# A change to a kernel

A Trainium2 kernel in raw Bass. Each change is traced through the code before it is run; then its result is given, and at the end why.

## The inputs

From the reference program:

~~~python
D_MODEL = 1024
BATCH = 1
SEQ = 1024
DEPTH = 2
CHUNK = 64
Q_BLOCK = 128
HEAD_DIM = 64
ROT_DIM = HEAD_DIM // 4
ROPE_THETA = 500000.0
EPS = 1e-6
N_FOX_HEADS = 8
N_DSA_HEADS = 8
N_IDX_HEADS = 8
IDX_DIM = 64
TOPK_MAX = 256
FOX_W = N_FOX_HEADS * HEAD_DIM
DSA_W = N_DSA_HEADS * HEAD_DIM
EVEN_SIZES = (FOX_W, FOX_W, FOX_W, N_FOX_HEADS,
              DSA_W, HEAD_DIM, HEAD_DIM,
              N_IDX_HEADS * IDX_DIM, IDX_DIM, N_IDX_HEADS)
EVEN_IN = FOX_W * 3 + N_FOX_HEADS + DSA_W + 2 * HEAD_DIM + N_IDX_HEADS * IDX_DIM + IDX_DIM + N_IDX_HEADS
EVEN_MIX = FOX_W + DSA_W
N_SWA_HEADS = 16
N_SWA_KV = 2
WINDOW = 128
WINDOW_CHUNKS = WINDOW // CHUNK
ODD_SIZES = (N_SWA_HEADS * HEAD_DIM, N_SWA_KV * HEAD_DIM, N_SWA_KV * HEAD_DIM)
ODD_IN = N_SWA_HEADS * HEAD_DIM + 2 * N_SWA_KV * HEAD_DIM
ODD_MIX = N_SWA_HEADS * HEAD_DIM
D_FF = 2816
CONV_W = 3
N_EVEN = (DEPTH + 1) // 2
N_ODD = DEPTH // 2
kernel_name = 'hybrid_fox_dsa_swa_convffn'
F32 = jnp.float32
def setup_inputs(seed: int = 0) -> dict:
    key = jax.random.key(seed)
    ks = jax.random.split(key, 16)
    n = jax.random.normal
    x = n(ks[0], (BATCH, SEQ, D_MODEL), F32)
    positions = (jax.random.randint(ks[1], (BATCH, 1), 0, 4096)
                 + jnp.arange(SEQ)[None, :]).astype(jnp.int32)
    norm_gains = 1.0 + 0.05 * n(ks[2], (DEPTH, 4, D_MODEL), F32)
    even_w_in = n(ks[3], (N_EVEN, D_MODEL, EVEN_IN), F32) * D_MODEL ** -0.5
    even_b_forget = 3.0 + 0.5 * n(ks[4], (N_EVEN, N_FOX_HEADS), F32)
    even_w_out = n(ks[5], (N_EVEN, EVEN_MIX, D_MODEL), F32) * EVEN_MIX ** -0.5
    odd_w_qkv = n(ks[6], (N_ODD, D_MODEL, ODD_IN), F32) * D_MODEL ** -0.5
    odd_sinks = 0.5 * n(ks[7], (N_ODD, N_SWA_HEADS), F32)
    odd_w_out = n(ks[8], (N_ODD, ODD_MIX, D_MODEL), F32) * ODD_MIX ** -0.5
    ffn_w_in = n(ks[9], (DEPTH, D_MODEL, 2 * D_FF), F32) * D_MODEL ** -0.5
    ffn_conv_w = n(ks[10], (DEPTH, CONV_W, 2 * D_FF), F32) * CONV_W ** -0.5
    ffn_conv_b = 0.01 * n(ks[11], (DEPTH, 2 * D_FF), F32)
    ffn_w_out = n(ks[12], (DEPTH, D_FF, D_MODEL), F32) * D_FF ** -0.5
    return {'x': x, 'positions': positions, 'norm_gains': norm_gains,
            'even_w_in': even_w_in, 'even_b_forget': even_b_forget, 'even_w_out': even_w_out,
            'odd_w_qkv': odd_w_qkv, 'odd_sinks': odd_sinks, 'odd_w_out': odd_w_out,
            'ffn_w_in': ffn_w_in, 'ffn_conv_w': ffn_conv_w, 'ffn_conv_b': ffn_conv_b,
            'ffn_w_out': ffn_w_out}
def setup_inputs(seed=0):
    import zlib
    import numpy as np
    out = dict(_drawn_inputs(seed))
    spreads = {}
    factors = {'odd_sinks': 8.0, 'ffn_conv_b': 4.343}
    for name, (base, spread) in spreads.items():
        noise = np.random.default_rng([zlib.crc32(name.encode()), seed]).standard_normal(out[name].shape)
        drawn = base * np.exp(spread * noise) if base else spread * noise
        out[name] = __import__('jax').numpy.asarray(drawn.astype(out[name].dtype))
    for name, factor in factors.items():
        out[name] = (out[name] * factor).astype(out[name].dtype)
    return out
~~~

## The kernel

This version passes the check below. Parts that the changes do not touch are left out, as marked.

~~~python
from contextlib import ExitStack
from itertools import accumulate
import numpy as np
import concourse.bass as bass
from concourse import mybir
F32 = mybir.dt.float32
F32R = mybir.dt.float32r
BF16 = mybir.dt.bfloat16
I32 = mybir.dt.int32
U32 = mybir.dt.uint32
ALU = mybir.AluOpType
ACT = mybir.ActivationFunctionType
AX = mybir.AxisListType
P = 128
T = 1024
D = 1024
KT = D // P
TB = T // P
HALF = 512
HD = 64
# ... lines 21 to 25 left out
NH = 8
# ... lines 27 to 34 left out
K_FREQ, K_EPS, K_ONE, K_NROW, K_BIT, K_END = 768, 769, 770, 771, 780, 812
# ... lines 36 to 42 left out
    kk = np.arange(2 * P)[None, :] // CHUNK - 2
# ... lines 44 to 56 left out
class Stage:
    used = []
    def __init__(self, nc, name):
        self.nc, self.name, self.ctx = nc, name, ExitStack()
# ... lines 61 to 66 left out
    def ps(self, name, shape):
        return self.ctx.enter_context(self.nc.psum_tensor(f"{self.name}_{name}", shape, F32))
    def sem(self, name):
        Stage.used.append(self.nc.alloc_semaphore(f"{self.name}_{name}"))
        return Stage.used[-1]
# ... lines 72 to 76 left out
class Halves:
    def __init__(self, hi, lo):
        self.hi, self.lo = hi, lo
# ... lines 80 to 82 left out
def three_passes(pe, outs, w_hi, w_lo, x_hi, x_lo, first, last, onto=False):
# ... lines 84 to 104 left out
def in_order(text):
    return [(w.rstrip("0123456789"), int(w[len(w.rstrip("0123456789")):])) for w in text.split()]
# ... lines 107 to 113 left out
class FrontWeights:
# ... lines 115 to 118 left out
    def __init__(self, st, w):
        self.raw = [st.sb(f"raw{s}", [P, KT, P], side="right") for s in range(2)]
        self.w_hi, self.w_lo = st.sb("w_hi", [P, 4, KT, P], F32R, side="right"), st.sb("w_lo", [P, 4, KT, P], F32R, side="right")
        self.prod = [st.ps(f"prod{s}", [P, T]) for s in range(2)]
        self.w_in = [st.sem(f"w_in{s}") for s in range(2)]
        self.hi_done, self.lo_done, self.prod_done = st.sem("hi_done"), st.sem("lo_done"), st.sem("prod_done")
        self.turns_in = st.sem("turns_in")
        self.w = w.rearrange("(k p) c -> p k c", p=P)
# ... lines 127 to 139 left out
        for c, width, to in self.pieces(n):
# ... lines 141 to 146 left out
    def lo(self, pool, n):
        pool.wait_ge(self.hi_done, n + 1)
        for k in range(0, KT, 2):
            lo = pool.tensor_tensor(self.w_lo[:, n % 4, k:k + 2], self.raw[n % 2][:, k:k + 2], self.w_hi[:, n % 4, k:k + 2].bitcast(F32), ALU.subtract)
# ... lines 151 to 156 left out
def setup_stage(nc, block, g, x, positions, norm_gains, conv_w, conv_b, b_forget, consts, gain, act, fw):
    with Stage(nc, "setup") as st:
# ... lines 159 to 167 left out
        ps = [st.ps(f"ps{i}", [P, KT, P]) for i in range(2)]
        pt = fw.prod[1][:, HALF:T]
        const_in, x_in, small_in, pos_in = st.sem("const_in"), [st.sem(f"x_in{b}") for b in range(TB)], st.sem("small_in"), st.sem("pos_in")
# ... lines 171 to 260 left out
        def _(dve):
            steps = [0]
# ... lines 263 to 266 left out
            def angles():
# ... lines 268 to 275 left out
                c2 = float(np.float32(np.round((two_pi - c1) * 2 ** 21) / 2 ** 21))
                c3 = two_pi - c1 - c2
                src = ang
                for c in (c1, c2, c3):
                    link(dve.scalar_tensor_tensor(out=red[:], in0=kturn[:], scalar=float(-c), in1=src[:],
                                                  op0=ALU.mult, op1=ALU.add))
                    src = red
# ... lines 283 to 321 left out
def even_front_stage(nc, block, g, fw, act, fqk, dq, fv, kk, dv, iw, isc, packs, select, rounds, pre, heads):
    N_KEY, N_MISC, N_IQ, N_FQK, N_DQ, N_FV = fw.N_KEY, fw.N_MISC, fw.N_IQ, fw.N_FQK, fw.N_DQ, fw.N_FV
    ROPED = [N_KEY] + [N_IQ + i for i in range(4)] + [N_DQ + i for i in range(4)]
    BLOCKS = range(2, TB)
    NB = len(BLOCKS)
    steps = [(h, b) for h in range(NH) for b in BLOCKS]
# ... lines 328 to 344 left out
    with Stage(nc, "front") as st:
# ... lines 346 to 356 left out
        H = [slice(h * HALF, (h + 1) * HALF) for h in range(2)]
# ... lines 358 to 492 left out
        def _(pool):
# ... lines 494 to 536 left out
            for c in range(0, T, T // 4):
                w = slice(c, c + T // 4)
                lo = pool.tensor_tensor(pre.k_lo[1][own, w], heads[1][2][own, w], pre.k_hi[1][own, w].bitcast(F32), ALU.subtract)
# ... lines 540 to 703 left out
    pre.hi_done, pre.lo_done, pre.bias_in, pre.fv_done, pre.fv_taken = pre_hi, pre_lo, pre_bias, fv_done, fv_taken
FIRST_ROPED = 13
SIGNS_BY_TILE = (0, 2, 4, 6, 8, 10, 12, 14, 16, 18, 20)
EARLY_ROUNDS = 26
KB = 1024
class OddFront:
    N_KEY, N_Q, N_V, N_ALL = 0, 1, 9, 10
    ROPED = list(range(9))
    COLUMN = [C_OK] + [C_OQ + P * i for i in range(8)] + [C_OV]
# ... lines 713 to 719 left out
    def __init__(self, nc, g, st, base, act, new_act, w, sinks, early, w_mix, mix_rows, x_src, x_mid, gains, ps, stats, x_in, x_out, gain_in,
                 sq1, iv1, sq2, iv2, mixed, summed, h_ready):
        self.nc, self.g, self.act, self.new_act = nc, g, act, new_act
        self.w, self.sinks, self.w_mix, self.mix_rows = w, sinks, w_mix, mix_rows
        self.x_src, self.x_mid, self.gains, self.ps = x_src, x_mid, gains, ps
        self.x_in, self.x_out, self.gain_in = x_in, x_out, gain_in
        self.sq1, self.iv1, self.sq2, self.iv2 = sq1, iv1, sq2, iv2
        self.mixed, self.summed, self.h_ready = mixed, summed, h_ready
        def at(nm, shape, dt, offset):
            return nc.alloc_sbuf_tensor_at(f"odd_{nm}", shape, dt, offset=offset)
        K = base
        self.mhi = [at(f"mhi{k}", [P, D], F32R, K + 4 * KB * k) for k in range(KT)]
        self.mraw = [at(f"mraw{k}", [P, D], F32, K + 32 * KB + 4 * KB * k) for k in range(KT)]
        self.mlo = [at(f"mlo{k}", [P, D], F32R, K + 32 * KB + 4 * KB * k) for k in range(KT)]
        W = K + 64 * KB
        self.raw = [at(f"raw{i}", [P, KT, P], F32, W + 4 * KB * (2 + i)) for i in range(2)]
# ... lines 736 to 743 left out
        self.o_lo = at("o_lo", [P, KT, P], F32R, W + 16 * KB)
# ... lines 745 to 769 left out
        self.w_in, self.sink_in = [st.sem(f"w_in{s}") for s in range(2)], st.sem("sink_in")
# ... lines 771 to 775 left out
        self.S_ready, self.mx_ready, self.nb_ready, self.arg_ready, self.exp_done, self.es_done = (
            st.sem(x) for x in ("S_ready", "mx_ready", "nb_ready", "arg_ready", "exp_done", "es_done"))
# ... lines 778 to 780 left out
        self.o_turned, self.o_hi_done, self.o_lo_done = st.sem("o_turned"), st.sem("o_hi_done"), st.sem("o_lo_done")
# ... lines 782 to 979 left out
    def gpsimd(self, pool):
# ... lines 981 to 988 left out
        for k in range(1, KT, 2):
            pool.wait_ge(self.m_hi, k + 1)
            for c in range(0, D, D // 4):
                w = slice(c, c + D // 4)
                lo = pool.tensor_tensor(self.mlo[k][:, w], self.mraw[k][:, w], self.mhi[k][:, w].bitcast(F32), ALU.subtract)
# ... lines 994 to 1013 left out
    def tensor(self, pe):
        N_KEY, N_V, N_Q, N_ALL, NG = self.N_KEY, self.N_V, self.N_Q, self.N_ALL, self.NG
        act, ident = self.act, self.g.const[:, K_ID:K_ID + P]
        H = [slice(h * HALF, (h + 1) * HALF) for h in range(2)]
# ... lines 1018 to 1256 left out
class Selection:
    ROUNDS = 31
    ORDER = (7, 2, 6, 3, 5, 4)
    BLOCKS = range(2, TB)
    BY_SIGN = (7, 6, 5)
    BY_COUNT = (4, 2, 3)
    def __init__(self, st, g, isc):
        nb = TB - 2
        self.g, self.isc, self.nb, self.n = g, isc, nb, 0
        self.rank = self.eq = None
        self.junk = [st.sb(f"junk{i}", [P, w], BF16, side="right") for i, w in enumerate((T, WIDTH[4]))]
        self.cnt, self.need, self.sgn, self.ok = (st.sb(x, [P, nb], side="right") for x in ("cnt", "need", "sgn", "ok"))
        self.need_early, self.minus = (st.sb(x, [P, nb], side="right") for x in ("need_early", "minus"))
        self.cand, self.upd = (st.sb(x, [P, nb], U32, side="right") for x in ("cand", "upd"))
        self.done, self.minus_ready, self.signed = st.sem("select_step"), st.sem("minus_ready"), st.sem("signed")
# ... lines 1272 to 1427 left out
class EarlyHeads:
    def __init__(self, nc, k_at, q_at, bias_at):
        def at(nm, shape, dt, offset):
            return nc.alloc_sbuf_tensor_at(f"pre_{nm}", shape, dt, offset=offset)
        self.k_hi = [at(f"k_hi{i}", [P, T], F32R, k_at + 4 * KB * i) for i in range(2)]
        self.k_lo = [at(f"k_lo{i}", [P, T], F32R, k_at + 4 * KB * (2 + i)) for i in range(2)]
        self.q = [at(f"q{i}", [P, T], F32R, q_at + 4 * KB * i) for i in range(2)]
        self.negc = [at(f"negc{i}", [P, T], F32, bias_at + 4 * KB * i) for i in range(2)]
# ... lines 1436 to 1442 stand in the diff
    last = [j - 1 for j in first[1:]] + [NPARTS - 1]
    RING, TURNS, AHEAD, EXP_AHEAD, NP, ROWS, GRP = 4, 2, 6, 4, 6, 8, 4
    BEHIND, PT = 2, 4
    HEADS = len(heads)
    FOX_PARTS = first[TB * NH]
# ... lines 1448 to 1451 left out
    with Stage(nc, "mix") as st:
# ... lines 1453 to 1461 left out
        assert nc.sbuf_base <= pre.bias_at
        k_lo.append(nc.alloc_sbuf_tensor_at("mix_k_lo2", [P, T], F32R, offset=spare[0]))
        select.rank, select.eq = (nc.alloc_sbuf_tensor_at(f"mix_{x}", [P, T], F32, offset=at) for x, at in zip(("rank", "eq"), spare[1:]))
        S_ready, S_taken, exp_done, T_ready = (st.sem(x) for x in ("S_ready", "S_taken", "exp_done", "T_ready"))
        copied_act, copied_dve, summed, rs_ready, O_taken = (st.sem(x) for x in ("copied_act", "copied_dve", "summed", "rs_ready", "O_taken"))
        hi_packed, lo_packed, key_hi, key_lo, k_hi_packed, k_lo_packed = (
# ... lines 1468 to 1473 stand in the diff
        work = [0] + list(accumulate(select.chore_work(i, rounds) for i in range(chores)))
        due = [sum(w * spare_time[-1] < work[-1] * t for w in work[:-1]) for t in spare_time]
        for b in range(2, TB):
            at = first[TB * NH + b] - 1
# ... lines 1478 to 1483 left out
        def pack_head_hi(act, h, what):
            x, r, k = heads[h]
            own, other = halves(r)
            if what == "own":
                act.wait_ge(S_ready, last[TB * (h - 1) - 1] + 1)
                act.activation(k_hi[h % 2][own, :], k[own, :], ACT.Copy).then_inc(k_hi_packed, 1)
            elif what == "other":
                act.activation(k_hi[h % 2][other, :], k[own, :], ACT.Copy).then_inc(k_hi_packed, 1)
# ... lines 1492 to 1496 left out
        def pack_head_lo(engine, h):
# ... lines 1498 to 1500 left out
            if h < NH:
                engine.wait_ge(k_hi_packed, 2 * (h - 2) + 1)
                own, other = halves(r)
                for i, to in enumerate((own, other)):
                    for c in range(0, T, T // 4):
                        w = slice(c, c + T // 4)
                        lo = engine.tensor_tensor(k_lo[h % 2][to, w], k[own, w], k_hi[h % 2][own, w].bitcast(F32), ALU.subtract)
# ... lines 1508 to 1528 left out
        def _(sp):
            sp.wait_ge(pre.fv_done, TB)
            for h in range(1, NH):
# ... lines 1532 to 1537 stand in the diff
            pool.wait_ge(pre.lo_done, 5)
            pool.wait_ge(first_other, 1)
            for c in range(0, T, T // 4):
                w = slice(c, c + T // 4)
                lo = pool.tensor_tensor(k_lo[1][other, w], heads[1][2][own, w], k_hi[1][own, w].bitcast(F32), ALU.subtract)
            lo.then_inc(first_other, 1)
            for h in range(2, HEADS):
                pack_head_lo(pool, h)
                if h == KEYS_AFTER:
                    pool.wait_ge(key_hi, 2)
                    for r in range(2):
                        pool.tensor_tensor(k_lo[2][HD * r:HD * r + HD, :], dsa_keys, k_hi[2][HD:P, :].bitcast(F32), ALU.subtract).then_inc(key_lo, 1)
# ... lines 1550 to 1605 left out
        def _(act):
# ... lines 1607 to 1611 left out
            def copy(j):
# ... lines 1613 to 1616 left out
                act.activation(pT[:, j % PT, 0:e - c], TR[j % TURNS][:, 0:e - c], ACT.Copy).then_inc(copied_act, 1)
            done = 0
            for j in range(NPARTS):
                if j == 2:
                    own, other = halves(1)
                    act.activation(k_hi[1][other, :], heads[1][2][own, :], ACT.Copy).then_inc(first_other, 1)
# ... lines 1623 to 1628 left out
                while done < N and first[done] <= j + EXP_AHEAD:
                    exp(done)
# ... lines 1631 to 1636 stand in the diff
                n, c, e = parts[j]
                i = j - first[n]
                dve.wait_ge(S_ready, j + 1)
                if n >= NP and i == 0:
                    dve.wait_ge(T_ready, last[n - NP] + 1)
                if fox(n) and n % TB == 0 and n:
                    dve.wait_ge(negc_in[steps[n]["h"] % 2], 16 * ((steps[n]["h"] + 1) // 2))
                if i:
                    dve.wait_ge(S_taken, j)
                elif TB * NH + 2 <= n < TB * NH + TB:
                    select.settle(dve)
                dve.tensor_tensor_reduce(prob[:, n % NP, c:e], S[j % RING][:, 0:e - c], bias(n, c, e), -0.125,
                                         low[:, n % ROWS, i - 1:i] if i else BIG, ALU.add, ALU.min,
                                         low[:, n % ROWS, i:i + 1]).then_inc(S_taken, 1)
# ... lines 1651 to 1656 left out
            def normalise(grp):
# ... lines 1658 to 1663 left out
                dve.tensor_tensor(x["o"][:, x["b"]:x["b"] + GRP, x["col"]:x["col"] + HD], sums[:, :, 0:HD],
                                  inv.to_broadcast([P, GRP, HD]), ALU.mult).then_inc(O_taken, 1)
            dve.wait_ge(pre.bias_in, 16)
# ... lines 1667 to 1679 left out
def act_halves(nc, name, offset):
    act = Halves(*([nc.alloc_sbuf_tensor_at(f"{name}_{p}{h}", [P, KT, HALF], F32R, offset=offset + 32 * KB * h + 16 * KB * i)
# ... lines 1682 to 1688 stand in the diff
    NP = 7 * NS
    A11, S2, S1, S3, A12, S4, A22 = range(7)
    DT = FT // 2
# ... lines 1692 to 1700 stand in the diff
        t = nc.alloc_sbuf_tensor_at(f"{name}_{nm}", shape, dt, offset=offset)
        size = int(np.prod(shape[1:])) * (2 if dt == BF16 else 4)
        ends[0] = max(ends[0], offset + size)
        return t
    if odd_mixer:
        G, SMALL, RING, Y, RAW = base, base + 90 * KB, base + 90 * KB + 512, base + 114 * KB + 512, base + 122 * KB + 512
        odd_input, act = act, act_halves(nc, "odd_act", base + 130 * KB + 512)
    else:
        RING, RAW, Y, G = base, base + 24 * KB, base + 32 * KB, base + 40 * KB
        SMALL = base + 128 * KB
# ... lines 1711 to 1726 left out
    s_hi = [at(f"s_hi{i}", [P, QUARTER, P], F32R, a) for i, a in enumerate(w_slots)]
    s_lo = [at(f"s_lo{i}", [P, QUARTER, P], F32R, a + 2 * KB) for i, a in enumerate(w_slots)]
    w_sum = [at(f"w_sum{i}", [P, QUARTER, P], F32, G + 64 * KB + 2 * KB * i) for i in range(2)]
    up = {x: at(f"up_{x}", [P, T], F32, G + 68 * KB + 4 * KB * i) for i, x in enumerate("gv")}
    merged = at("merged", [P, HALF], F32, G + 76 * KB)
    gate_out = at("gate_out", [P, T], F32, G + 78 * KB)
    ss1, std1, inv1, ss2, std2, inv2 = (at(n, [P, 2 * TB], F32, SMALL + 64 * i)
# ... lines 1734 to 1739 stand in the diff
            self.x = [at(f"x{i}{nm}", [P, D], F32, ring + 4 * KB * i) for i in range(2)]
            self.junk = at(f"junk{nm}", [P, D], BF16, ring + 8 * KB)
            self.h = [at(f"h{i}{nm}", [P, D], F32, th + 4 * KB * i) for i in range(2)]
    R = HALF_OF
    n_mid = Norm("m", G + 64 * KB, G + 72 * KB, Y)
    n_out = Norm("o", G + 22 * KB, G + 30 * KB, RAW)
# ... lines 1746 to 1756 left out
    s4_lo, s4_hi = (at(f"s4_{x}", [P, DT, HALF], F32R, G + a * KB) for a, x in ((0, "lo"), (44, "hi")))
    wt = at("wt", [P, DT, HALF], F32, R)
    c2 = at("c2", [P, TB // 2, D], F32, R + 32 * KB)
    c11 = at("c11", [P, TB // 2, HALF], F32, Y)
    raw_up = [at(f"raw{i}", [P, KT, P], F32, RAW + 4 * KB * i) for i in range(2)]
# ... lines 1762 to 1770 stand in the diff
    off = {"g": 0, "v": FT}
    tapw = lambda x, t, i: g.conv[:, (layer * 3 + t) * 2 * FT + off[x] + i:(layer * 3 + t) * 2 * FT + off[x] + i + 1]
    biasw = lambda x, i: g.conv[:, 6 * 2 * FT + layer * 2 * FT + off[x] + i:6 * 2 * FT + layer * 2 * FT + off[x] + i + 1]
    rows_of = lambda t: t.rearrange("(b p) d -> b p d", p=P)
    ident = g.const[:, K_ID:K_ID + P]
    with Stage(nc, name) as st:
        st.sb("arena", [P, (194 * KB + 512 if odd_mixer else 129 * KB) // 4])
        raw_in = [st.sem(f"raw_in{i}") for i in range(2 if odd_mixer else 4)]
        gain_in = [st.sem(f"gain_in{i}") for i in range(2)]
        x_in, x_out = [st.sem(f"x_in{i}") for i in range(2)], [st.sem(f"x_out{i}") for i in range(2)]
        if not odd_mixer:
            mhi_done, mlo_done, rt1, rt2 = st.sem("mhi_done"), st.sem("mlo_done"), st.sem("rt1"), st.sem("rt2")
            o_turned, o_hi, o_lo = st.sem("o_turned"), st.sem("o_hi"), st.sem("o_lo")
# ... lines 1784 to 1806 left out
        out_sq1, out_rt1, out_iv1, out_mixed, out_summed = (st.sem(f"out_{x}") for x in ("sq1", "rt1", "iv1", "mixed", "summed"))
        out_sq2, out_rt2, out_iv2, out_h, out_turned, out_hi, out_lo = (st.sem(f"out_{x}") for x in ("sq2", "rt2", "iv2", "h", "turned", "hi", "lo"))
# ... lines 1809 to 1816 stand in the diff
        if ahead:
            next_in, next_hi, next_lo = [st.sem(f"next_in{i}") for i in range(2)], st.sem("next_hi"), st.sem("next_lo")
# ... lines 1819 to 1825 stand in the diff
        def out_bank(p, b):
            return ps_bank(out_bank_index(p, b))
# ... lines 1828 to 1861 left out
        for q in range(-1, steps_of(P3)):
            early = {P7: "t3", P6: "t2", P4: "t4", P5: "t1"}.get((q + 1) // DT)
# ... lines 1864 to 1868 left out
        BY_POOL = 3
        def out_bank_index(p, b):
# ... lines 1871 to 1876 stand in the diff
            eng.wait_ge(odd.h_lo_done, 2 * TB) if odd else eng.wait_ge(lo_done, TB)
        def bank_index(m):
# ... lines 1879 to 1884 left out
        def weight_of(r, q):
            raw = raw_pair[raw_set(r)]
            return {A11: raw["g"][:, 0:QUARTER, :], A12: raw["g"][:, QUARTER:KT, :], S4: raw["g"][:, QUARTER:KT, :],
                    S3: raw["v"][:, 0:QUARTER, :], A22: raw["v"][:, QUARTER:KT, :], S1: w_sum[0][:], S2: w_sum[1][:]}[q]
        with nc.Block() as block:
            @block.sync
            def _(sp):
                def load_gains(i, norm, first, second):
                    sp.dma_start(norm.g1[:], first.partition_broadcast(P)).then_inc(gain_in[i], 16)
# ... lines 1894 to 1907 stand in the diff
                    elif odd:
                        sp.wait_ge(odd.O_taken, odd.NG)
                    else:
                        sp.wait_ge(mlo_done, 5 + u)
                    i, x = u // 2, "gv"[u % 2]
                    sp.dma_start(raw_up[u % 2][:], wi[:, :, (off[x] + i) * P:(off[x] + i + 1) * P]).then_inc(raw_in[u % 2], 16)
# ... lines 1914 to 1935 left out
                def load_wt(j):
# ... lines 1937 to 1940 left out
                    sp.dma_start(wt[:, j, :], wo[(DT + j) * P:(DT + j + 1) * P, H[1]]).then_inc(wt_in[j % 4], 16)
                def load_quarter(i):
# ... lines 1943 to 1953 left out
                    sems, u = (gated_in, NEAR.index(i)) if x < 2 else (far_in, i - 2 * DT)
                    if u >= 4:
# ... lines 1956 to 1966 stand in the diff
                    sp.wait_ge(o_turned, TB)
                    load_gains(0, n_mid, gains[0], gains[1])
# ... lines 1969 to 2029 left out
            def _(sc):
# ... lines 2031 to 2094 left out
                def part_square(b):
                    sc.wait_ge(o11_done, b + 1)
                    sc.activation(n_out.junk[:, H[0]], c11[:, b, :], ACT.Square, accum_out=ss1[:, b:b + 1]).then_inc(part_sq, 1)
                    sc.wait_ge(part_sq, b + 1)
                def out_first(b):
# ... lines 2100 to 2102 left out
                    if b < TB // 2:
                        sc.wait_ge(o21_done, b + 1)
                        sc.wait_ge(o22_done, b + 1)
                        src, shift = c2[:, b, :], g.const[:, K_EPS:K_EPS + 1]
                    else:
                        sc.wait_ge(o12_done, b - TB // 2 + 1)
                        sc.wait_ge(part_ready, 1)
                        src, shift = out_bank(P3, b - TB // 2), std1[:, b - TB // 2:b - TB // 2 + 1]
                    sc.activation(n_out.junk[:] if b < TB // 2 else n_out.junk[:, H[0]], src, ACT.Square, accum_out=ss1[:, n:n + 1]).then_inc(out_sq1, 1)
                    sc.wait_ge(out_sq1, b + 1)
# ... lines 2113 to 2120 stand in the diff
                    sc.wait_ge(out_sq2, b + 1)
                    sc.activation(std2[:, n:n + 1], ss2[:, n:n + 1], ACT.Sqrt, bias=g.const[:, K_EPS:K_EPS + 1],
                                  scale=1.0 / D).then_inc(out_rt2, 1)
                def out_split(b):
                    if not onward:
                        return
                    for i in range(2 * b, 2 * b + 2):
                        sc.wait_ge(out_turned, i + 1)
                        k = 4 * (i % 2)
                        sc.activation(act.block(act.hi, b)[:, k:k + 4, :], turn_bank(i).rearrange("p (k c) -> p k c", k=4), ACT.Copy).then_inc(out_hi, 1)
                def mix_and_norms():
                    for what, i in FIRST_STEPS:
# ... lines 2133 to 2141 stand in the diff
                        if b in (2, 3):
                            split_h(b - 2, ps[2 + b % 2])
                        first(b, ps[b % 2])
                        if b >= 3:
                            split_h(b - 1, ps[2 + (b - 1) % 2])
# ... lines 2147 to 2152 left out
                def tap_last(x, i):
                    if i < PLAIN:
                        u = 2 * i + "gv".index(x)
                        sc.wait_ge(tile_done, u + 1)
                        src = ps[u % 4]
                    else:
                        for part in (c11_done, c12_done) if x == "g" else (c21_done, c22_done):
                            sc.wait_ge(part, i - PLAIN + 1)
                        src = up[x]
# ... lines 2162 to 2242 left out
                for what, b in LAST_STEPS:
# ... lines 2244 to 2252 left out
                        out_split(b)
                    elif what == "next" and ahead:
# ... lines 2255 to 2262 stand in the diff
                    pool.wait_ge(whi_done, u + 1)
                    pool.tensor_tensor(wlo[u % 3][:], raw_up[u % 2][:], whi[u % 3][:].bitcast(F32), ALU.subtract).then_inc(up_lo, 1)
# ... lines 2265 to 2275 left out
                for i in range(2):
                    pool.wait_ge(x_out[i], 16 * TB // 2)
# ... lines 2278 to 2293 left out
                for i in range(2 if ahead else 0):
                    pool.wait_ge(next_hi, i + 1)
                    for k in range(0, KT, 2):
                        lo = pool.tensor_tensor(next_w[1][i][:, k:k + 2], next_raw[i][:, k:k + 2], next_w[0][i][:, k:k + 2].bitcast(F32), ALU.subtract)
                    lo.then_inc(next_lo, 1)
            @block.tensor
            def _(pe):
# ... lines 2301 to 2370 left out
                def out_turn(b):
# ... lines 2372 to 2374 left out
                    for i in range(2 * b, 2 * b + 2):
# ... lines 2376 to 2378 left out
                        for k in range(4):
                            c = (4 * (i % 2) + k) * P
# ... lines 2381 to 2388 stand in the diff
                    mm.then_inc(o_turned, 1)
                def mix_block(b, ks):
# ... lines 2391 to 2408 stand in the diff
                        pe.wait_ge(o_lo, b + 1)
                        pe.wait_ge(mixed, b - 1)
                        mix_block(b, range(KT)).then_inc(mix_ready, 1)
                        if b == 2:
                            pe.wait_ge(o_lo, TB)
# ... lines 2414 to 2481 left out
            def _(dve):
# ... lines 2483 to 2508 left out
                def taps(x, i):
                    src = ps[(2 * i + "gv".index(x)) % 4] if i < PLAIN else up[x]
# ... lines 2511 to 2546 left out
                def weight_sums(r):
                    if r >= NS:
                        return
                    raw = raw_pair[raw_set(r)]
# ... lines 2551 to 2638 left out
                def part_bias():
                    dve.wait_ge(part_sq, TB // 2)
                    dve.tensor_scalar(std1[:, 0:TB // 2], ss1[:, 0:TB // 2], 1.0 / D, EPS, ALU.mult, ALU.add).then_inc(part_ready, 1)
                def out_mix(b):
                    n = TB + b
                    if b == 0:
                        dve.wait_ge(gain_in[1], 32 if onward else 16)
# ... lines 2646 to 2650 left out
                    else:
                        if b >= TB // 2 + 2:
                            dve.wait_ge(step_done, steps_of(P3) + WHOLE)
                        else:
                            dve.wait_ge(b_lo, NQ)
# ... lines 2656 to 2667 stand in the diff
                        return
                    dve.wait_ge(out_rt2, b + 1)
                    dve.reciprocal(inv2[:, n:n + 1], std2[:, n:n + 1]).then_inc(out_iv2, 1)
                    dve.wait_ge(out_iv2, b + 1)
                    dve.scalar_tensor_tensor(out=out_h_of(b), in0=n_out.x[n % 2][:], scalar=inv2[:, n:n + 1], in1=n_out.g2[:],
# ... lines 2673 to 2681 left out
                def mix_and_norms():
                    for what, i in FIRST_STEPS:
                        if what == "heads":
# ... lines 2685 to 2694 stand in the diff
                        mix(b, ps[b % 2])
                        add(b)
                        if b >= 3:
                            split_h(b - 1, ps[2 + (b - 1) % 2])
                        scale(b)
                    split_h(TB - 1, ps[2 + (TB - 1) % 2])
                def lo_part(u):
                    dve.wait_ge(whi_done, u + 1)
                    dve.tensor_tensor(wlo[u % 3][:], raw_up[u % 2][:], whi[u % 3][:].bitcast(F32), ALU.subtract).then_inc(up_lo, 1)
# ... lines 2704 to 2708 left out
                for i in range(2):
                    dve.wait_ge(x_out[i], 16 * TB // 2)
# ... lines 2711 to 2769 left out
def build(nc, x, positions, norm_gains, even_w_in, even_b_forget, even_w_out, odd_w_qkv, odd_sinks, odd_w_out,
# ... lines 2771 to 2774 left out
    g = G()
    with Stage(nc, "main") as st:
        g.const = st.sb("const", [P, K_END])
        g.conv = st.sb("conv", [P, 352])
# ... lines 2779 to 2784 stand in the diff
        x_mid = nc.dram_tensor("x_mid", [T, D], F32).ap()
        x_odd = nc.dram_tensor("x_odd", [T, D], F32).ap()
# ... lines 2787 to 2789 left out
            return Halves(*([scope.sb(f"{p}{h}", [P, KT, HALF], F32R, side=side) for h in range(2)] for p in ("hi", "lo")))
# ... lines 2791 to 2793 left out
        select = Selection(bias, g, isc)
        eh = Stage(nc, "e_h")
        act = halves_of(eh, "right")
        act_at = nc.sbuf_top
        wring = Stage(nc, "wring")
        fw = FrontWeights(wring, even_w_in[0])
        with nc.Block() as block:
            setup_stage(nc, block, g, x, positions, norm_gains, ffn_conv_w, ffn_conv_b, even_b_forget, consts, row(0, 0), act, fw)
            with Stage(nc, "even") as ev:
                fv_at = -(-nc.sbuf_base // 32) * 32
                fv = ev.sb("fv", [P, TB, NH, VW])
                fqk_at = -(-nc.sbuf_base // 32) * 32
                fqk = ev.sb("fqk", [P, 8, T])
                dq = ev.sb("dq", [P, 4, T])
                kk = ev.sb("kk", [P, T])
                dv = ev.sb("dv", [P, TB, VW])
                iw = ev.sb("iw", [P, TB, NH])
                pack_at = [fv_at + 4096 * i for i in range(4)] + [fqk_at + 4096 * i for i in (2, 3)]
                k_hi, k_lo, *qp = [nc.alloc_sbuf_tensor_at(f"even_{nm}", [P, T], F32R, offset=at)
                                   for nm, at in zip(("ik_hi", "ik_lo", "q0", "q1", "q2", "q3"), pack_at)]
                early = EARLY_ROUNDS
# ... lines 2815 to 2820 stand in the diff
                trunk_ps = Stage(nc, "trunk")
                ps = [trunk_ps.ps(f"ps{i}", [P, T]) for i in range(4)]
                o_dsa, o_fox = (o.sb(x, [P, TB, D // 2], side="right") for x in ("o_dsa", "o_fox"))
                dsa_bias = lambda b: (const[:, K_CHUNK:K_CHUNK + P] if b == 0 else const[:, K_DSA1:K_DSA1 + 2 * P] if b == 1
                                      else isc[:, packed(b)])
                steps = [dict(h=h, b=b, nk=(b + 1) * P, col=h * HD, o=o_fox, v=lambda kt, h=h: fv[:, kt, h, :])
# ... lines 2827 to 2833 stand in the diff
            o.__exit__(None, None, None)
# ... lines 2835 to 2841 stand in the diff
        trunk_ps.__exit__(None, None, None)
_INS = ['x', 'positions', 'norm_gains', 'even_w_in', 'even_b_forget', 'even_w_out', 'odd_w_qkv', 'odd_sinks',
# ... lines 2844 to 2854 left out
~~~

## The check

Each version is built for the chip and then run in the instruction-level simulator with its race detector on. The run must end, and the outputs must be finite and agree with the reference within bounds. A version can fail by a data race, a semaphore race, a deadlock, NaN or inf, wrong values, a read of memory that it has not written, or a refusal by the build. The simulator fills memory that was never written with NaN and refuses most reads of bytes that still belong to an earlier tile.

## Change 1, to the kernel above

~~~diff
--- before.py
+++ after.py
@@ -1436,7 +1436,13 @@
         self.mask_id, self.mask = (at(x, [P, P], F32R, bias_at + 8 * KB + 4 * P * i) for i, x in enumerate(("mask_id", "mask")))
         self.q_at, self.q_end = q_at, q_at + 8 * KB
         self.bias_at = bias_at
-def causal_stage(nc, block, g, ps, heads, dsa_keys, spare, steps, select, rounds, pre):
+class FirstMix:
+    RAWS, HIS = 4, 2
+    def __init__(self, nc, hi_at, raw_at):
+        self.hi_at = hi_at
+        self.hi = [nc.alloc_sbuf_tensor_at(f"first_mhi{k}", [P, D], F32R, offset=hi_at + 4 * KB * k) for k in range(self.HIS)]
+        self.raw = [nc.alloc_sbuf_tensor_at(f"first_raw{k}", [P, D], F32, offset=raw_at + 4 * KB * k) for k in range(self.RAWS)]
+def causal_stage(nc, block, g, ps, heads, dsa_keys, spare, steps, select, rounds, pre, w_mix, first_mix):
     parts = [(n, c, min(x["nk"], c + HALF)) for n, x in enumerate(steps) for c in range(0, x["nk"], HALF)]
     N, NPARTS = len(steps), len(parts)
     first = [next(j for j, p in enumerate(parts) if p[0] == n) for n in range(N)]
@@ -1468,6 +1474,7 @@
             st.sem(x) for x in ("hi_packed", "lo_packed", "key_hi", "key_lo", "k_hi_packed", "k_lo_packed"))
         negc_in = [st.sem(f"negc_in{s}") for s in range(2)]
         first_other = st.sem("first_other")
+        mix_in, mix_hi = st.sem("mix_in"), st.sem("mix_hi")
         chores = select.late_chores(rounds)
         CHORE_PARTS = first[TB * NH + TB - 1]
         spare_time = list(accumulate(4 * (e - c) + 20 if j >= AHEAD + BEHIND else 0 for j, (n, c, e) in enumerate(parts[:CHORE_PARTS])))
@@ -1532,6 +1539,10 @@
                 if h >= 2:
                     sp.wait_ge(S_taken, last[TB * (h - 1) - 1] + 1)
                 sp.dma_start(negc[h % 2][:], g.negc_dram[h:h + 1, :].partition_broadcast(P)).then_inc(negc_in[h % 2], 16)
+            sp.wait_ge(S_taken, last[TB * (NH - 1) - 1] + 1)
+            for k, raw in enumerate(first_mix.raw):
+                sp.dma_start(raw[:], w_mix[P * k:P * k + P, :]).then_inc(mix_in, 16)
+            sp.wait_ge(mix_in, 16 * first_mix.RAWS)
         @block.gpsimd
         def _(pool):
             own, other = halves(1)
@@ -1631,6 +1642,11 @@
                     done += 1
                 if not by_dve[j]:
                     copy(j)
+            act.wait_ge(S_ready, NPARTS)
+            act.wait_ge(mix_in, 16 * first_mix.RAWS)
+            for hi, raw in zip(first_mix.hi, first_mix.raw):
+                act.activation(hi[:], raw[:], ACT.Copy).then_inc(mix_hi, 1)
+            act.wait_ge(mix_hi, first_mix.HIS)
         @block.vector
         def _(dve):
             def bias_max(j):
@@ -1682,7 +1698,7 @@
                     for h in range(2)] for i, p in enumerate(("hi", "lo"))))
     act.offset = offset
     return act
-def trunk_stage(nc, g, name, layer, act, w_mix, mix_rows, w_in, w_out, gains, x_src, x_mid, x_dst, onward, ps, odd_mixer=None, ahead=None, heads=None):
+def trunk_stage(nc, g, name, layer, act, w_mix, mix_rows, w_in, w_out, gains, x_src, x_mid, x_dst, onward, ps, odd_mixer=None, ahead=None, heads=None, first_mix=None):
     PLAIN = 3
     NT_UP = 2 * PLAIN
     NS = FT - PLAIN
@@ -1692,9 +1708,7 @@
     NQ = 7 * DT
     P1, P7, P6, P4, P5, P2, P3 = range(7)
     WHOLE = 5
-    MIX_PIECES = len(mix_rows(0))
-    MIX_ROWS = P // MIX_PIECES
-    MIX_LOADS = 0 if odd_mixer else 2 * MIX_PIECES
+    MIX_LOADS = 0 if odd_mixer else 1
     base = -(-nc.sbuf_base // 32) * 32
     ends = [base]
     def at(nm, shape, dt, offset):
@@ -1734,6 +1748,7 @@
                                         for i, n in enumerate(("ss1", "std1", "inv1", "ss2", "std2", "inv2")))
     mhi = at("mhi", [P, KT, D], F32R, G)
     mlo = at("mlo", [P, KT, D], F32R, G + 32 * KB)
+    assert odd_mixer or first_mix.hi_at == G
     class Norm:
         def __init__(self, nm, rows, ring, th):
             self.g1, self.g2 = at(f"g1{nm}", [P, D], F32, rows), at(f"g2{nm}", [P, D], F32, rows + 4 * KB)
@@ -1762,9 +1777,9 @@
     raw_pair[1] = dict(zip("gv", raw_up))
     raw_set = lambda r: (NS - 1 - r) % 2
     raw_far = [at(f"rawm{i}", [P, KT, P], F32, Y + 4 * KB * i) for i in range(2)]
+    flat = lambda t: t[:].rearrange("p k c -> p (k c)")
     def raw_mix(k):
-        return raw_up[k] if k < 2 else raw_far[k - 2] if k < 4 else raw_mix(k - 4)
-    flat = lambda t: t[:].rearrange("p k c -> p (k c)")
+        return first_mix.raw[k][:] if k < first_mix.RAWS else flat((raw_up + raw_far)[k - first_mix.RAWS])
     H = [slice(h * HALF, (h + 1) * HALF) for h in range(2)]
     wi = w_in[layer].rearrange("(k p) c -> p k c", p=P)
     wo = w_out[layer]
@@ -1809,8 +1824,9 @@
         odd = odd_mixer and OddFront(nc, g, st, base, odd_input, act, *odd_mixer, w_mix, mix_rows, x_src, x_mid, gains, ps,
                                      ([ss1, ss2], [std1, std2], [inv1, inv2]), x_in, x_out, gain_in[0],
                                      sq1, iv1, sq2, iv2, mixed, summed, h_ready)
-        FIRST_STEPS = in_order("heads0 heads1 mix0 mix1 heads2 heads3 mix2 heads4 heads5 mix3 heads6 heads7 mix4 mix5 mix6 mix7")
-        heads_bank = lambda b: ps[2 + b % 2].rearrange("p (k c) -> p k c", k=KT)
+        FIRST_STEPS = in_order("mix0 heads0 heads1 mix1 heads2 heads3 mix2 heads4 mix3 heads5 mix4 heads6 mix5 mix6 mix7 heads7")
+        HEADS_AT = (2, 3, 1, 2, 3, 2, 3, 2)
+        heads_bank = lambda b: ps[HEADS_AT[b]].rearrange("p (k c) -> p k c", k=KT)
         last_in = lambda n, ring: n + (NP - 1 - n) // ring * ring
         slot_free = lambda u: last_in(2 + u, NW) + 1
         MIXES = 0 if odd else TB
@@ -1819,7 +1835,7 @@
             next_raw = [at(f"next_raw{i}", [P, KT, P], F32, unit(2 + i)) for i in range(2)]
             next_w = [[at(f"next_{part}{i}", [P, KT, P], F32R, unit(u + j)) for i, u in enumerate((0, 4))] for j, part in enumerate(("hi", "lo"))]
         Y_AT, X_AT = (5, 6, 7, 0), (2, 1, 3, 4)
-        TURN_IN = [(0, 2), (1, 1), (1, 6)]
+        TURN_IN = [(0, 2), (1, 1), (1, 4)]
         TURN_AT = [5, 6, 7, 0] + [5, 6, 7] * 4
         def ps_bank(i):
             return ps[i // 2][:, H[i % 2]]
@@ -1871,6 +1887,8 @@
             return (X_AT if p in (P1, P6, P5, P3) else Y_AT)[b]
         def out_h_of(b):
             return c2[:, b, :] if b < TB // 2 else n_out.h[b % 4][:]
+        def out_x_of(b):
+            return n_out.x[b % 2][:] if onward or b < TB - 2 else c2[:, b - TB + 2, :]
         def all_products(eng):
             eng.wait_ge(product_done, NP)
         def wait_act(eng):
@@ -1894,14 +1912,17 @@
                     if second is not None:
                         sp.dma_start(norm.g2[:], second.partition_broadcast(P)).then_inc(gain_in[i], 16)
                 def load_x(n):
-                    if n >= 2:
+                    if n >= 2 * TB - 2 and not onward:
+                        sp.wait_ge(out_summed, n - 2 * TB + 3)
+                        sp.wait_ge(x_in[n % 2], 16 * (n // 2))
+                    elif n >= 2:
                         sp.wait_ge(x_out[n % 2], 16 * (n // 2))
                     if 2 <= n < TB + 2:
                         sp.wait_ge(h_ready, n - 1 if not odd or n < TB else TB)
                     elif n >= TB + 2 and onward:
                         sp.wait_ge(out_h, n - TB - 1)
                     src = rows_of(x_src if n < TB else x_mid)[n % TB]
-                    sp.dma_start((n_mid if n < TB else n_out).x[n % 2][:], src).then_inc(x_in[n % 2], 16)
+                    sp.dma_start(n_mid.x[n % 2][:] if n < TB else out_x_of(n - TB), src).then_inc(x_in[n % 2], 16)
                 def load_up(u):
                     if u >= 2:
                         sp.wait_ge(up_lo, u - 1)
@@ -1956,11 +1977,8 @@
                         sp.wait_ge(sems[u % 4], 16 * (u // 4))
                     sp.dma_start(quarters[x][:, j, :], gated_dram[f, :, H[h]]).then_inc(sems[u % 4], 16)
                 def mix_loads():
-                    for k in range(KT):
-                        if k >= 4:
-                            sp.wait_ge(mlo_done, k - 3)
-                        for i, r in enumerate(mix_rows(k)):
-                            sp.dma_start(flat(raw_mix(k))[MIX_ROWS * i:MIX_ROWS * (i + 1), :], w_mix[r:r + MIX_ROWS, :]).then_inc(raw_in[k % 4], 16)
+                    for k in range(first_mix.RAWS, KT):
+                        sp.dma_start(raw_mix(k), w_mix[P * k:P * k + P, :]).then_inc(raw_in[k % 4], 16)
                         if k == 5:
                             load_x(0)
                             load_x(1)
@@ -2113,8 +2131,13 @@
                     sc.activation(std1[:, n:n + 1], ss1[:, n:n + 1], ACT.Sqrt, bias=shift, scale=1.0 / D).then_inc(out_rt1, 1)
                 def out_second(b):
                     n = TB + b
+                    if not onward and b == TB - 1:
+                        for i in range(2):
+                            sc.wait_ge(out_summed, b + 1 + i)
+                            sc.dma_start(rows_of(x_dst)[b, :, H[i]], out_x_of(b)[:, H[i]]).then_inc(x_out[n % 2], 16)
+                        return
                     sc.wait_ge(out_summed, b + 1)
-                    sc.dma_start(rows_of(x_dst)[b], n_out.x[n % 2][:]).then_inc(x_out[n % 2], 16)
+                    sc.dma_start(rows_of(x_dst)[b], out_x_of(b)).then_inc(x_out[n % 2], 16)
                     if not onward:
                         return
                     sc.activation(n_out.junk[:], n_out.x[n % 2][:], ACT.Square, accum_out=ss2[:, n:n + 1]).then_inc(out_sq2, 1)
@@ -2133,9 +2156,11 @@
                         if what == "heads":
                             sc.wait_ge(o_turned, i + 1)
                             sc.activation(act.block(act.hi, i), heads_bank(i), ACT.Copy).then_inc(o_hi, 1)
-                        else:
-                            sc.wait_ge(raw_in[i % 4], 16 * MIX_PIECES * (i // 4 + 1))
-                            sc.activation(mhi[:, i, :], flat(raw_mix(i)), ACT.Copy).then_inc(mhi_done, 1)
+                        elif i >= first_mix.HIS:
+                            if i >= first_mix.RAWS:
+                                sc.wait_ge(raw_in[i % 4], 16)
+                            sc.wait_ge(mlo_done, min(i - 1, first_mix.RAWS))
+                            sc.activation(mhi[:, i, :], raw_mix(i), ACT.Copy).then_inc(mhi_done, 1)
                     for b in range(TB):
                         if b < 3:
                             split_w(b)
@@ -2255,8 +2280,8 @@
                         sc.wait_ge(next_in[b], 16)
                         sc.wait_ge(step_done, steps_of(P3) + WHOLE)
                         sc.activation(next_w[0][b][:], next_raw[b][:], ACT.Copy).then_inc(next_hi, 1)
-                for i in range(2):
-                    sc.wait_ge(x_out[i], 16 * TB)
+                sc.wait_ge(x_out[0], 16 * TB)
+                sc.wait_ge(x_out[1], 16 * TB if onward else 16 * (TB + 1))
             @block.gpsimd
             def _(pool):
                 def lo(u):
@@ -2381,8 +2406,8 @@
                             mm = pe.transpose(turn_bank(i)[:, k * P:(k + 1) * P], out_h_of(b)[:, c:c + P], ident)
                         mm.then_inc(out_turned, 1)
                 def turn_heads(b):
-                    if b >= 2:
-                        pe.wait_ge(o_lo, b - 1)
+                    if b >= 3:
+                        pe.wait_ge(o_lo, HEADS_AT[:b].index(HEADS_AT[b]) + 1 if b < 5 else b - 1)
                     for k in range(HALF // P if b < 2 else 0, KT):
                         part, c = heads[k * P // HALF], k * P % HALF
                         mm = pe.transpose(heads_bank(b)[:, k, :], part[:, b, c:c + P], ident)
@@ -2391,18 +2416,25 @@
                     for k in ks:
                         if b == 0:
                             pe.wait_ge(mlo_done, k + 1)
+                            pe.wait_ge(o_lo, 1)
+                        elif b == 1:
+                            pe.wait_ge(o_lo, 3)
                         mm = three_passes(pe, [ps[b % 2][:, h] for h in H], act.block(act.hi, b)[:, k, :], act.block(act.lo, b)[:, k, :],
                                           [mhi[:, k, h] for h in H], [mlo[:, k, h] for h in H], k == 0, k == KT - 1)
                     return mm
                 def mix_blocks():
-                    for b in range(TB):
+                    for b in range(3):
                         turn_heads(b)
-                        if b in (3, 5, 7):
-                            for two in range(2):
-                                pe.wait_ge(o_lo, two + 1)
-                                mix_block(two, [b // 2 - 1])
-                    for two in range(2):
-                        mix_block(two, [3])
+                    mix_block(0, [0])
+                    turn_heads(3)
+                    turn_heads(4)
+                    mix_block(0, [1])
+                    mix_block(1, [0, 1])
+                    for k in (2, 3):
+                        turn_heads(k + 3)
+                        mix_block(0, [k])
+                        mix_block(1, [k])
+                    turn_heads(7)
                     for two in range(2):
                         mix_block(two, range(4, KT)).then_inc(mix_ready, 1)
                     for b in range(2, TB):
@@ -2656,12 +2688,19 @@
                         parts = [(out_h_of(b)[:, H[0]], c11[:, b - TB // 2, :], H[0]), (out_h_of(b)[:, H[1]], out_bank(P3, b - TB // 2), H[1])]
                     for dst, src, c in parts:
                         mixed_now = dve.scalar_tensor_tensor(out=dst, in0=src, scalar=inv1[:, n:n + 1], in1=n_out.g1[:, c], op0=ALU.mult, op1=ALU.mult)
+                        if c == H[0] and not onward and b == TB - 1:
+                            mixed_now.then_inc(out_mixed, 1)
                     mixed_now.then_inc(out_mixed, 1)
                 def out_add(b):
                     n = TB + b
+                    dve.wait_ge(x_in[n % 2], 16 * (n // 2 + 1))
+                    if not onward and b == TB - 1:
+                        for i in range(2):
+                            dve.wait_ge(out_mixed, b + 1 + i)
+                            dve.tensor_tensor(out_x_of(b)[:, H[i]], out_x_of(b)[:, H[i]], out_h_of(b)[:, H[i]], ALU.add).then_inc(out_summed, 1)
+                        return
                     dve.wait_ge(out_mixed, b + 1)
-                    dve.wait_ge(x_in[n % 2], 16 * (n // 2 + 1))
-                    dve.tensor_tensor(n_out.x[n % 2][:], n_out.x[n % 2][:], out_h_of(b), ALU.add).then_inc(out_summed, 1)
+                    dve.tensor_tensor(out_x_of(b), out_x_of(b), out_h_of(b), ALU.add).then_inc(out_summed, 1)
                 def out_scale(b):
                     n = TB + b
                     if not onward:
@@ -2685,10 +2724,11 @@
                             dve.wait_ge(o_hi, i + 1)
                             dve.tensor_tensor(act.block(act.lo, i), heads_bank(i), act.block(act.hi, i).bitcast(F32), ALU.subtract).then_inc(o_lo, 1)
                         else:
-                            dve.wait_ge(mhi_done, i + 1)
+                            if i >= first_mix.HIS:
+                                dve.wait_ge(mhi_done, i - first_mix.HIS + 1)
                             if i:
-                                dve.wait_ge(o_turned, min(TB, 2 * i))
-                            dve.tensor_tensor(mlo[:, i, :], flat(raw_mix(i)), mhi[:, i, :].bitcast(F32), ALU.subtract).then_inc(mlo_done, 1)
+                                dve.wait_ge(o_turned, min(TB, 2 * i - 1))
+                            dve.tensor_tensor(mlo[:, i, :], raw_mix(i), mhi[:, i, :].bitcast(F32), ALU.subtract).then_inc(mlo_done, 1)
                     for b in range(TB):
                         if b in (2, 3):
                             split_h(b - 2, ps[2 + b % 2])
@@ -2779,6 +2819,7 @@
         g.sin = st.sb("sin", [P, T])
         g.cos = st.sb("cos", [P, T])
         g.bf = st.sb("bf", [NH, 16])
+        rest_at = -(-nc.sbuf_base // 32) * 32
         g.negc_dram = nc.dram_tensor("negc_dram", [NH, T], F32).ap()
         g.gated_dram = nc.dram_tensor("gated_dram", [FT, P, T], F32).ap()
         g.turn_dram = nc.dram_tensor("turn_dram", [3, ROT // 2, T], F32).ap()
@@ -2815,6 +2856,7 @@
                 heads = [(fqk[:, h // 2, :], h % 2, fqk[:, 4 + h // 2, :]) for h in range(NH)]
                 heads += [(dq[:, h // 2, :], h % 2, None) for h in range(NH)]
                 pre = EarlyHeads(nc, act_at + 48 * KB, act_at - 8 * KB, act_at + 16 * KB)
+                first_mix = FirstMix(nc, rest_at + 104 * KB, act_at + 4 * KB)
                 even_front_stage(nc, block, g, fw, act, fqk, dq, fv, kk, dv, iw, isc, (qp, k_hi, k_lo), select, early, pre, heads)
                 wring.__exit__(None, None, None)
                 eh.__exit__(None, None, None)
@@ -2827,7 +2869,8 @@
                          for h in range(NH) for b in range(TB)]
                 steps += [dict(h=NH + h, b=b, nk=(b + 1) * P, col=h * HD, o=o_dsa, v=lambda kt: dv[:, kt, :], bias=dsa_bias(b))
                           for h in range(NH) for b in range(TB)]
-                causal_stage(nc, block, g, ps, heads, kk[HD:P, :], [fqk_at + 4 * KB * i for i in (1, 0, 4)], steps, select, select.ROUNDS - early, pre)
+                causal_stage(nc, block, g, ps, heads, kk[HD:P, :], [fqk_at + 4 * KB * i for i in (1, 0, 4)], steps, select, select.ROUNDS - early, pre,
+                             even_w_out[0], first_mix)
         with Stage(nc, "rest") as rs:
             act = act_halves(nc, "rest", -(-nc.sbuf_base // 32) * 32)
             rs.sb("act", [P, 16 * KT * P])
@@ -2835,7 +2878,7 @@
             bias.__exit__(None, None, None)
             Stage.recycle(nc)
             early = trunk_stage(nc, g, "l0", 0, act, even_w_out[0], lambda k: [P * k], ffn_w_in, ffn_w_out, (row(0, 1), row(0, 2), row(0, 3), row(1, 0)),
-                        x[0], x_mid, x_odd, True, ps, ahead=(odd_w_qkv[0], OddFront.COLUMN), heads=(o_fox, o_dsa))
+                        x[0], x_mid, x_odd, True, ps, ahead=(odd_w_qkv[0], OddFront.COLUMN), heads=(o_fox, o_dsa), first_mix=first_mix)
             Stage.recycle(nc)
         trunk_stage(nc, g, "l1", 1, act, odd_w_out[0], lambda k: [HD * (4 * (k // 2) + k % 2), HD * (4 * (k // 2) + 2 + k % 2)], ffn_w_in, ffn_w_out, (row(1, 1), row(1, 2), row(1, 3), None),
                         x_odd, x_mid, out[0], False, ps, odd_mixer=(odd_w_qkv[0], odd_sinks, early))
~~~

### Trace

1. Hunks in order.
 - `FirstMix`: two F32R `hi` tiles at `hi_at` and four F32 `raw` tiles at `raw_at`, 4 KiB each.
 - `causal_stage`: semaphores `mix_in` and `mix_hi`; SP loads four raws; ACT makes two hi tiles.
 - `trunk_stage`: `MIX_LOADS` 2 to 1, an assert on G, new `raw_mix`, new `FIRST_STEPS`, `HEADS_AT` using ps[1], `TURN_IN` (1,6) to (1,4).
 - Tail of the second layer: `out_x_of`, `load_x`, `out_second`, `out_mix`, `out_add`, final `x_out` counts.
 - Trunk start: `mix_loads`, ACT, DVE and PE orders.
 - `build`: `rest_at`, `FirstMix(nc, rest_at + 104 * KB, act_at + 4 * KB)`.

2. Does `first_mix.hi_at == G` hold? The act tile is `[P, 16 * KT * P]`, 65,536 bytes, so `base` = rest_at + 64 KiB and G = base + 40 KiB = rest_at + 104 KiB, provided nothing stays on the left after `bf`. The printed allocations after it are DRAM, PSUM or side "right", or are made in the `even` stage, which closes before `rest` opens; a few lines there are left out. `first_mhi0/1` then name exactly the bytes of `mhi[:, 0:2, :]`.

3. Who owns the raw bytes when SP loads them? The tiles cover act_at+4 to act_at+20 KiB. `bias_at` is act_at+16 KiB, so `raw[3]` covers `pre.negc[0]`. The last head with h % 2 == 0 is 6. SP first waits `S_taken >= last[TB * (NH - 1) - 1] + 1`, the last part of step 55, which ends head 6. Head 7 uses slot 1. That closes slot 0, if `negc` is `pre.negc`. Whether anything in this stage owns act_at+4 to +16 KiB is decided in lines 1453-1461, left out.

4. The hi tiles are written after `act.wait_ge(S_ready, NPARTS)`, when every score product has finished. `pre.q` sits at act_at-8 KiB, roughly the same bytes, and feeds scores only. `mix_in` collects four DMAs and is waited only at 64, the full total, so no partial count is used. SP and ACT both wait for their work before the block ends, so the trunk sees finished bytes.

5. In the trunk the raws lie inside later `mhi` rows. How far is act_at from G? Estimate: const 3248 + conv 1408 + sin/cos 8192 + bf 64 = 12,912, so rest_at = 12,928. On the right, scores of about 33 x 128 words, junk and small tiles make about 20 KiB, then 64 KiB of act, from 208 KiB: act_at is near 126,976, about 640 bytes below G + 8 KiB. The packed widths are not printed, so this is approximate. `raw[k]` starts near G + 12 + 4k KiB, slightly less.

6. `mhi[i]` therefore covers raw[i-3] and a sliver of raw[i-2]. ACT waits `mlo_done >= min(i - 1, RAWS)`: i=2 needs mlo 0 (reader of raw[0]), wait 1; i=3 needs mlo 1, wait 2; i=5 needs mlo 3, wait 4; i=6, 7 wait 4. Sources raw[2], raw[3] are not under their own outputs. Closed.

7. `mlo[i]` overwrites attention outputs. Placing `o_fox` at act_at+32 KiB (allocated from the right after act is freed), it starts near G+39.4 KiB, 2 KiB per block. `mlo[1]` reaches block 0: DVE waits `2 * i - 1` = 1. `mlo[2]` reaches block 2: waits 3. `mlo[4]` reaches block 6: waits 7. `mlo[5]` meets o_dsa: waits 8. The looser count still covers each overlap.

8. `mix_loads` for k=4..7 drops the `mlo_done` wait. The targets are now four distinct tiles, raw_up then raw_far, each loaded once, so no reuse needs it. `raw_in[k % 4]` rises once to 16; ACT waits 16. Next, `load_up(0)` waits `mlo_done, 5 + u`, when mlo 4 has read raw_up[0]. `MIX_LOADS = 1` agrees with one earlier increment.

9. Do the three engine orders lock? PE turns 0, 1, 2 freely into ps[2], ps[3], ps[1]; mix_block(0,[0]) needs mlo 1 and o_lo 1. DVE mix0 needs nothing, because its hi came from the earlier stage; heads0 needs o_hi 1. Turn 3 waits index of bank 2 plus one = o_lo 1; turn 4 waits o_lo 2 (bank 3). mix_block(1,[0,1]) waits o_lo 3, so ps[1] has been read by both ACT and DVE. Turn 5 waits o_lo 4, turn 6 o_lo 5, turn 7 o_lo 6: the previous users of those banks are blocks 3, 4 and 5.

10. Continuing: DVE mix2 needs mhi_done 1 and o_turned 3. ACT mix2 comes after heads3 (o_turned 4), which PE reaches with only o_lo 1. DVE mix3 needs o_turned 5 and mhi_done 2; ACT mix3 follows heads4. PE then turns 6 after o_lo 5, and heads4 on DVE precedes mix3. Turn 7 needs heads5, which follows mix3 in the DVE list. mix4 needs o_turned 7, mix5 needs 8; PE performs turn 7 before asking for mlo 5. heads7 comes last on both engines, with later blocks waiting `o_lo`. No cycle. Blocks 0 and 1 keep banks ps[2] and ps[3], so their earlier half-turns still match.

11. Tail of the second layer. `out_x_of(6)`, `(7)` are c2[0], c2[1]. `load_x(14)` waits out_summed 1, so DVE has finished its last read of `out_h_of(0)` = c2[0]; ACT's Square read precedes that through rt1, iv1 and mixed. n=15 waits 2. The replaced `x_out` wait protected n_out.x, no longer the target. `x_in[0] >= 112` keeps loads 12 and 14 apart. The x_mid row was complete when n=8 and 9 waited x_out 64, on the same SP stream.

12. Block 7 increments out_mixed twice, once for H[0] and once after the loop for H[1], giving 8 and 9; DVE's halves wait 8 and 9 and raise out_summed to 8 and 9; ACT stores on those. Stores on x_out[1]: 7 full plus 2 halves = 9 x 16, equal to `16 * (TB + 1)`; x_out[0] gets 8 x 16. Only final totals are waited.

13. `TURN_IN` (1,4) moves a turn earlier on PE. Could it wait on something PE has yet to issue? Its use is in left-out lines. Blocks b < 4 come from `c2`, with `o21_done` and `o22_done`, which points to work before P3, yet the exact order cannot be followed.

14. Forecast: every printed overlap has a closing wait. The riskiest access is the raw load during the mix stage, closed for `negc` by the `S_taken` wait; the rest of that region and `TURN_IN` remain unseen. A pass is expected; a race there would be the next most likely outcome.

Verdict before the run: it passes the check (chance of passing: 79 in 100).

### Result

The version read memory that it had not written, or went out of bounds.

~~~text
RuntimeError: Attempt to read data for sbuf tensor l0_mhi_7814 (id: 143) accessed memory that's potentially conflicting with
  - first_mhi0_417 (line 1443, 
~~~

## Trying a fix

The message refuses a read through `l0_mhi` of bytes belonging to `first_mhi0`, created at line 1443 in `FirstMix`; it is cut after that. `act.activation(hi[:], raw[:], ACT.Copy)` writes rows 0 and 1 through `first_mhi0` and `first_mhi1`. The trunk skips them on ACT through `elif i >= first_mix.HIS`, so `l0_mhi` never writes them. Yet DVE reads `mhi[:, i, :]` for `mlo`, and PE reads `mhi[:, k, h]`. Equal addresses, asserted by `first_mix.hi_at == G`, do not pass ownership to the new tile. The change's skipped writes expose those two old reads. A repair must read rows 0 and 1 through the tiles that wrote them. One selector serves both printed readers, covers `first_mhi1`, and keeps the early conversion. The raws already use this form in `raw_mix`.

~~~diff
--- before.py
+++ after.py
@@ -1781,4 +1781,6 @@
     def raw_mix(k):
         return first_mix.raw[k][:] if k < first_mix.RAWS else flat((raw_up + raw_far)[k - first_mix.RAWS])
+    def mhi_row(k):
+        return first_mix.hi[k][:] if k < first_mix.HIS else mhi[:, k, :]
     H = [slice(h * HALF, (h + 1) * HALF) for h in range(2)]
     wi = w_in[layer].rearrange("(k p) c -> p k c", p=P)
@@ -2421,5 +2423,5 @@
                             pe.wait_ge(o_lo, 3)
                         mm = three_passes(pe, [ps[b % 2][:, h] for h in H], act.block(act.hi, b)[:, k, :], act.block(act.lo, b)[:, k, :],
-                                          [mhi[:, k, h] for h in H], [mlo[:, k, h] for h in H], k == 0, k == KT - 1)
+                                          [mhi_row(k)[:, h] for h in H], [mlo[:, k, h] for h in H], k == 0, k == KT - 1)
                     return mm
                 def mix_blocks():
@@ -2729,5 +2731,5 @@
                             if i:
                                 dve.wait_ge(o_turned, min(TB, 2 * i - 1))
-                            dve.tensor_tensor(mlo[:, i, :], raw_mix(i), mhi[:, i, :].bitcast(F32), ALU.subtract).then_inc(mlo_done, 1)
+                            dve.tensor_tensor(mlo[:, i, :], raw_mix(i), mhi_row(i).bitcast(F32), ALU.subtract).then_inc(mlo_done, 1)
                     for b in range(TB):
                         if b in (2, 3):
~~~

DVE and PE now read rows 0 and 1 through `first_mix.hi`, the tiles written in the mix stage, and rows 2 to 7 through `l0_mhi`, which ACT writes. Addresses, counts and waits stay as they were. The patch brings little risk of its own. What remains is a second fault that the refusal hid: left-out owners of the raw bytes, the earlier turn in `TURN_IN`, or the new tail of the second layer. A pass is more likely than not. Chance of passing: 83 in 100.

The patched version passed the check.

The pass confirms that the refusal came from the name used for rows 0 and 1, and shows no second fault on this check; the patched version was not run on a chip. The patch only quiets the check: DVE and PE read the same addresses, with the same values and waits as before. It gives up no overlap and no part of the change. `TURN_IN` and the new tail passed with the rest, and no run tested them alone.

## Why change 1 failed

The deciding rule is the check's own: most reads, through a later tile, of bytes that still belong to an earlier one are refused, even where both have the same address. The kernel before the change had `sc.activation(mhi[:, i, :], ...)` for every i, so `mhi` owned its bytes before any read.

On a chip the read would likely return the right data (not run): `first_mix.hi_at == G` is asserted, both layouts are 4 KiB rows per k, and ACT waits `mix_hi` before its block ends.

The trace in hindsight. Step 2 stopped short. It found, rightly, that "`first_mhi0/1` then name exactly the bytes of `mhi[:, 0:2, :]`" and closed there, taking equal addresses as enough. Step 4 repeated this with "so the trunk sees finished bytes": true of the data, but not of the name it is read through. Step 9's "DVE mix0 needs nothing" is true of waits only; its read through `mhi` needed a write through `mhi`.

Listing the writers of `mhi` beside its readers would have shown the gap: the printed writer gives i = 2 to 7, while DVE and PE also read rows 0 and 1.

The recounts of the waits in steps 9 to 12 (`o_lo`, `o_turned`, `x_in`, `out_mixed`, `x_out`) hold, but two remarks beside them do not. In step 10, PE reaches turn 3 with `mlo_done` 1 as well as `o_lo` 1, because `mix_block(0, [0])` comes first; there is still no cycle. In step 12, "Only final totals are waited" is true of the two half stores but not of `x_out` as a whole: `load_x` also waits on smaller counts of `x_out`. Step 14's "every printed overlap has a closing wait" weighed order only, never ownership.

To carry over. When a change moves the first writes of part of a tile into an earlier stage through a second tile at the same offset, check that each later read goes through the name that wrote the bytes. An assert that the addresses agree does not satisfy this checker.
